# A change to a kernel

A Trainium2 kernel in raw Bass for eight cores. Each change is traced through the code before it is run; then its result is given, and at the end why.

## The inputs

From the reference program:

~~~python
D_MODEL = 1024
BATCH = 1
SEQ = 1024
DEPTH = 1
CHUNK = 64
PLE_DIM = 256
RET_HEADS = 4
RET_QK_DIM = 64
RET_V_DIM = 128
RET_ROT_BASE = 10000.0
ATT_Q_HEADS = 8
ATT_KV_HEADS = 2
ATT_HEAD_DIM = 64
WINDOW = 128
WINDOW_CHUNKS = WINDOW // CHUNK
ROPE_THETA = 500000.0
ROPE_DIM = ATT_HEAD_DIM // 4
D_FF = 2816
CONV_WIDTH = 3
LN_EPS = 1e-5
RMS_EPS = 1e-6
NEG_INF = -1e30
ALPHA = (2.0 * DEPTH) ** 0.25
BETA = (8.0 * DEPTH) ** -0.25
RET_Q_W = RET_HEADS * RET_QK_DIM
RET_V_W = RET_HEADS * RET_V_DIM
ATT_Q_W = ATT_Q_HEADS * ATT_HEAD_DIM
ATT_KV_W = ATT_KV_HEADS * ATT_HEAD_DIM
IN_WIDTHS = (RET_Q_W, RET_Q_W, RET_V_W, RET_V_W, ATT_Q_W, ATT_KV_W, ATT_KV_W)
IN_SCALES = (1.0, 1.0, BETA, 1.0, 1.0, 1.0, BETA)
IN_SPLITS = tuple(int(s) for s in np.cumsum(IN_WIDTHS)[:-1])
IN_COLS = sum(IN_WIDTHS)
MIX_WIDTH = RET_V_W + ATT_Q_W
kernel_name = "hybrid_retention_swa_sink_layer"
_drawn_inputs = setup_inputs
def setup_inputs(seed: int = 0) -> dict:
    key = jax.random.key(seed)
    ks = jax.random.split(key, 16)
    def nrm(k, shape, scale):
        return jax.random.normal(k, shape, jnp.float32) * scale
    x = nrm(ks[0], (BATCH, SEQ, D_MODEL), 1.0)
    p = nrm(ks[1], (DEPTH, BATCH, SEQ, PLE_DIM), 1.0)
    positions = (jax.random.randint(ks[2], (BATCH, 1), 0, 4096, jnp.int32)
                 + jnp.arange(SEQ, dtype=jnp.int32)[None, :])
    col_scale = jnp.concatenate([jnp.full((w,), s, jnp.float32) for w, s in zip(IN_WIDTHS, IN_SCALES)])
    w_in = nrm(ks[3], (DEPTH, D_MODEL, IN_COLS), D_MODEL ** -0.5) * col_scale
    w_out = nrm(ks[4], (DEPTH, MIX_WIDTH, D_MODEL), MIX_WIDTH ** -0.5 * BETA)
    attn_sinks = nrm(ks[5], (DEPTH, ATT_Q_HEADS), 0.5)
    ln1_g = 1.0 + nrm(ks[6], (DEPTH, D_MODEL), 0.02)
    ln1_b = nrm(ks[7], (DEPTH, D_MODEL), 0.02)
    w_up = nrm(ks[8], (DEPTH, D_MODEL, 2 * D_FF), D_MODEL ** -0.5)
    conv_w = nrm(ks[9], (DEPTH, CONV_WIDTH, 2 * D_FF), CONV_WIDTH ** -0.5)
    conv_b = nrm(ks[10], (DEPTH, 2 * D_FF), 0.02)
    w_down = nrm(ks[11], (DEPTH, D_FF, D_MODEL), D_FF ** -0.5 * BETA)
    ln2_g = 1.0 + nrm(ks[12], (DEPTH, D_MODEL), 0.02)
    ln2_b = nrm(ks[13], (DEPTH, D_MODEL), 0.02)
    w_ple_gate = nrm(ks[14], (DEPTH, D_MODEL, D_MODEL), D_MODEL ** -0.5)
    w_ple_proj = nrm(ks[15], (DEPTH, PLE_DIM, D_MODEL), PLE_DIM ** -0.5)
    return {"x": x, "p": p, "positions": positions, "w_in": w_in, "w_out": w_out,
            "attn_sinks": attn_sinks, "ln1_g": ln1_g, "ln1_b": ln1_b, "w_up": w_up,
            "conv_w": conv_w, "conv_b": conv_b, "w_down": w_down, "ln2_g": ln2_g,
            "ln2_b": ln2_b, "w_ple_gate": w_ple_gate, "w_ple_proj": w_ple_proj}
def setup_inputs(seed=0):
    import zlib
    import numpy as np
    out = dict(_drawn_inputs(seed))
    spreads = {}
    factors = {'attn_sinks': 8.0,
     'ln1_g': 2.9,
     'ln1_b': 3.079,
     'conv_b': 7.234,
     'ln2_g': 3.214,
     'ln2_b': 3.055}
    for name, (base, spread) in spreads.items():
        noise = np.random.default_rng([zlib.crc32(name.encode()), seed]).standard_normal(out[name].shape)
        drawn = base * np.exp(spread * noise) if base else spread * noise
        out[name] = __import__('jax').numpy.asarray(drawn.astype(out[name].dtype))
    for name, factor in factors.items():
        out[name] = (out[name] * factor).astype(out[name].dtype)
    return out
~~~

## The kernel

This version passes the check below. Parts that the changes do not touch are left out, as marked.

~~~python
import itertools
import numpy as np
import concourse.bass as bass
from concourse import mybir
from contextlib import ExitStack
P = 128
CORES = 8
TOKENS = 1024
MODEL = 1024
NK = MODEL // P
CHUNK = 64
RET_HEADS, RET_QK, RET_V = 4, 64, 128
PAIRS = RET_HEADS // 2
Q_HEADS, KV_HEADS, HEAD = 8, 2, 64
GROUP = Q_HEADS // KV_HEADS
FF = 2816
NF = FF // P
ROPE_DIM = HEAD // 4
HALF_R, HALF_A = RET_QK // 2, ROPE_DIM // 2
ALPHA = 2.0 ** 0.25
LN_EPS, RMS_EPS = 1e-5, 1e-6
HALO = 2
QW = P + HALO
WIN = 2 * P
Q0 = WIN - QW
PRE_T = TOKENS // P - 2
W = 512
MASKED = -1e30
WARM_UP = 8
ANGLE_MAGIC = 1.5 * 2.0 ** 23
TWO_PI = (6.28125, 1.9340515136718750e-3, 1.2551362e-6)
PI_BELOW = 3.1415925
A_PERM_R, A_PERM_A = 0, P
A_FREQ_R, A_FREQ_A = 2 * P, 2 * P + 1
A_FREQ_PRE = 2 * P + 2
A_END = A_FREQ_PRE + HALF_R
B_QDEC = 0
B_KDEC = B_QDEC + PAIRS * QW
B_KDEC_PRE = B_KDEC + RET_HEADS
B_SDEC = B_KDEC_PRE + PRE_T * RET_HEADS
B_IDENT = B_SDEC + PAIRS
B_DECAY = B_IDENT + P
B_DECAY_H = B_DECAY + RET_HEADS * P
B_END = B_DECAY_H + RET_HEADS * HALO
C_PREV_MASK, C_HALO_KEEP = 0, 1
S_SINK, S_SINK_H, S_LN1 = 2, 6, 8
S_END = S_LN1 + 2 * NK
UNIT = 2048
SLOTS = 14
PREVIOUS = ["xT0", "xT1", "xT2", "x0", "x1", "x2"]
OTHERS = ["xw", "rk_hi", "x0_hi", "x1_hi", "x2_hi", "kx"]
GATES = 4
UNITS = ["rk", "xw", "rk_hi", "akv", "rq", "aq0", "aq1", "rg0", "rg1", "rv0", "rv1", "xT0", "xT1", "xT2", "x0", "x0_hi",
         "x1", "x1_hi", "x2", "x2_hi", "ple", "kx", "out0", "out1", "out2", "out3"]
LEAD = ["rk", "akv"]
LEAD_CUTS = {"rk": (0, 1, 2, 4, 6, NK), "xw": (0, 1, 2, 4, 6, NK), "akv": (0, 2, 4, 6, NK)}
SLOT = {"akv": 0, "rq": 1, "aq0": 2, "aq1": 3, "rg0": 4, "rg1": 5, "xT0": 6, "xT1": 7, "rk": 8, "rv0": 9, "rv1": 10,
        "rk_hi": 11, "xw": 12, "xT2": 13, "x0": 0, "x1": 1, "x2": 2, "x0_hi": 3, "x1_hi": 4, "x2_hi": 5, "kx": 6, "ple": 7,
        "out0": 8, "out1": 11, "out2": 13, "out3": 3}
TURNS = [4, 5, 1, 2, 0, 6, 9, 10, 8, 11]
GATE_HI = [12, 7, 13, 3]
# ... lines 62 to 64 left out
GATE_PARTS = 4
GATE_FROM = 4
# ... lines 67 to 74 left out
SHARED = [u for u in UNITS if u not in PREVIOUS + OTHERS + LEAD]
def build(nc, lead, xw, x_units, w_units, cst_a_in, cst_q_in, cst_b_in, small_in, pos_in, conv_in, ln2, pT_in, out):
    fp32, f32r = mybir.dt.float32, mybir.dt.float32r
    ALU, ACT, AX = mybir.AluOpType, mybir.ActivationFunctionType, mybir.AxisListType
    ctx = ExitStack()
    with ctx:
        offsets = {}
        place = {"next": nc.sbuf_base + (-nc.sbuf_base) % 64}
        def sb(name, shape, dt=fp32):
            t = nc.alloc_sbuf_tensor_at(name, [P] + list(shape), dt, offset=place["next"])
            offsets[t.name] = place["next"]
            size = 4 * int(np.prod(shape))
            place["next"] += size + (-size) % 32
            assert place["next"] <= nc.sbuf_top, name
            return t
        def over(name, first, shape, dt=fp32):
            return nc.alloc_sbuf_tensor_at(name, [P] + list(shape), dt, offset=offsets[first.name])
        def sem(name):
            return ctx.enter_context(nc.semaphore(name))
# ... lines 94 to 97 left out
        cst_a, cst_b = sb("cst_a", [A_END]), sb("cst_b", [B_END])
        small = sb("small", [S_END])
        conv = sb("conv", [NF, 8])
        ones_rms, ones_ln, alpha_ident = sb("ones_rms", [P]), sb("ones_ln", [P]), sb("alpha_ident", [P])
        minus_half, eps_rms, eps_ln = sb("minus_half", [1]), sb("eps_rms", [1]), sb("eps_ln", [1])
# ... lines 103 to 112 left out
        N_TRIG = 2 * WIN + PRE_T * HALF_R
# ... lines 114 to 116 left out
        rk_raw, rq_raw, aq_raw, ak_raw = (sb("rk_raw", [PAIRS, WIN]), sb("rq_raw", [PAIRS, QW]),
                                          sb("aq_raw", [GROUP, QW]), sb("ak_raw", [WIN]))
# ... lines 119 to 135 left out
        probs, probs_h = sb("probs", [2, 4, P]), sb("probs_h", [KV_HEADS, P])
        probsT, probsT_h = sb("probsT", [2, 4, P]), sb("probsT_h", [KV_HEADS, GROUP * HALO])
        stat = sb("stat", [3, 6, 4])
        y_sq, y_normed, y_rstd = sb("y_sq", [2, 2 * QW]), sb("y_normed", [2, 2 * QW]), sb("y_rstd", [2, 2 * QW])
        k_tables = over("k_tables", y_sq, [2, PRE_T, RET_HEADS, HALF_R])
        assert offsets[y_sq.name] + 4 * 2 * PRE_T * RET_HEADS * HALF_R <= place["next"]
        cos_k, sin_k = k_tables[:, 0, :, :, :], k_tables[:, 1, :, :, :]
        place["end"], place["next"] = place["next"], first_half
        conv_ab, g_ff = sb("conv_ab", [2, 2, P]), sb("g_ff", [2, P])
        g_hi, g_lo = sb("g_hi", [4, P], f32r), sb("g_lo", [4, P], f32r)
        down_hi, down_lo = sb("down_hi", [3, MODEL], f32r), sb("down_lo", [3, MODEL], f32r)
        gains = sb("gains", [2, MODEL])
        bn, mean = sb("bn", [2, 6]), sb("mean", [2])
        var2, rstd2 = sb("var2", [1]), sb("rstd2", [1])
# ... lines 150 to 155 left out
        ident = cst_b[:, B_IDENT:B_DECAY]
# ... lines 157 to 165 left out
        trig_r = (cos[:, 0:WIN], sin[:, 0:WIN])
        trig_a = (cos[:, WIN:2 * WIN], sin[:, WIN:2 * WIN])
        trig_pre = tuple(t[:, 2 * WIN:N_TRIG].rearrange("p (t f) -> p t f", t=PRE_T) for t in (cos, sin))
        banks = [ctx.enter_context(nc.psum_tensor(f"bank{j}", [P, W], fp32)) for j in range(8)]
        def bank(j):
            return banks[j][:, :]
        U_BANK, D_BANK, T_BANK, GATE_BANK = ((6, 7), (0, 2)), (3, 1), (6, 7), (0, 2, 3)
        OUT_BANK, GROUPS = (0, 7, 6), (slice(0, 3), slice(3, 6), slice(6, NK))
        PIECES = (slice(0, W), slice(W, W + W // 2), slice(W + W // 2, 2 * W))
        def before(u):
            return next((v for v in reversed(UNITS[:UNITS.index(u)]) if SLOT[v] == SLOT[u]), None)
        landed = {u: sum(SLOT[v] == SLOT[u] and v not in OTHERS + LEAD for v in UNITS[:n + 1])
                  for n, u in enumerate(UNITS)}
        def unit(u, shape, buffer=slots):
            t = buffer[SLOT[u]][:, :]
            return t.rearrange("p (a b) -> p a b", a=shape[0]) if len(shape) == 2 else \
                t.rearrange("p (a b c) -> p a b c", a=shape[0], b=shape[1])
        unit_in = [sem(f"unit_in{j}") for j in range(SLOTS)]
        lead_in = {u: [sem(f"{u}_in{j}") for j in range(len(c) - 1)] for u, c in LEAD_CUTS.items()}
        cst_a_s, cst_q_s, cst_b_s, pos_s, small_s, conv_s, pT_s, gains_s = (
            sem(n) for n in ("cst_a", "cst_q", "cst_b", "pos", "small", "conv", "pT", "gains"))
        out_s = sem("out")
        filled = sem("filled")
        angle_s, sine_s = sem("angle"), sem("sine")
        proj_rk, proj_ak, proj_rq, proj_aq, proj_v, proj_rg = (
            sem("proj_" + n) for n in ("rk", "ak", "rq", "aq", "v", "rg"))
        raw_rk, raw_ak, raw_rq, raw_aq = (sem("raw_" + n) for n in ("rk", "ak", "rq", "aq"))
        swap_rk, swap_ak, swap_rq, swap_aq = (sem("swap_" + n) for n in ("rk", "ak", "rq", "aq"))
        rot_rk, rot_ak, rot_rq, rot_aq = (sem("rot_" + n) for n in ("rk", "ak", "rq", "aq"))
        v_s, v_even_s, silu_s = sem("v"), sem("v_even"), sem("silu")
        rk_hi_s, rk_lo_s, xT_lo_s, x_lo_s, x_hi_s = (
            sem(n) for n in ("rk_hi", "rk_lo", "xT_lo", "x_lo", "x_hi"))
        pre_proj, pre_read, pre_rot, k_hi_s, k_lo_s = (sem(n) for n in ("pre_proj", "pre_read", "pre_rot", "k_hi", "k_lo"))
        kprev_T, kprev_s = sem("kprev_T"), sem("kprev")
        r_score, r_decayed = sem("r_score"), sem("r_decayed")
# ... lines 201 to 217 left out
        FILLS = 8
        GATE_TASKS = GATES * GATE_PARTS
        def gate_part(q):
            return q // GATE_PARTS, slice(q % GATE_PARTS * (UNIT // GATE_PARTS),
                                          (q % GATE_PARTS + 1) * (UNIT // GATE_PARTS))
        def wait_unit(engine, u):
            engine.wait_ge(unit_in[SLOT[u]], 16 * landed[u])
        def lead_tile(u, j):
            a, b = LEAD_CUTS[u][j:j + 2]
            return slots[SLOT[u]][:, a * WIN:b * WIN]
        def lead_part(u, j):
            a, b = LEAD_CUTS[u][j:j + 2]
            flat, at = (xw, 0) if u == "xw" else (lead, LEAD.index(u) * P * UNIT)
            return flat[at + a * P * WIN:at + b * P * WIN].rearrange("(p c) -> p c", p=P)
        def last_use(u):
            kind = u.rstrip("0123456789")
            j = int(u[len(kind):] or 0)
            return {"rk": (pre_proj, PRE_T), "rk_hi": (pre_proj, PRE_T), "xw": (l_x, 1),
                    "akv": (proj_v, 1), "rq": (proj_rq, 1), "aq": (proj_aq, j + 1), "rg": (proj_rg, j + 1),
                    "rv": (st_done, 1), "kx": (st_done, 1),
                    "xT": (pre_proj, 2 * j + 2),
                    "x": (kx_done, NK), "x0_hi": (kx_done, NK), "x1_hi": (kx_done, NK), "x2_hi": (kx_done, NK),
                    "out": (o_done, (1, 2, 2, 3)[j % 4]), "ple": (ple_done, 1),
                    "up": (u_done, 2 * j + 2), "down": (down_lo_s, 2 * j + 2)}[kind]
        block = ctx.enter_context(nc.Block())
        @block.sync
        def _(sp):
            def load(u):
                if before(u):
                    sp.wait_ge(*last_use(before(u)))
                src = x_units[PREVIOUS.index(u)] if u in PREVIOUS else w_units[SHARED.index(u)]
                sp.dma_start(slots[SLOT[u]][:, :], src).then_inc(unit_in[SLOT[u]], 16)
            for j in range(len(LEAD_CUTS["rk"]) - 1):
                sp.dma_start(lead_tile("rk", j), lead_part("rk", j)).then_inc(lead_in["rk"][j], 16)
                if j == 1:
                    sp.dma_start(posi[:, :], pos_in).then_inc(pos_s, 16)
                if j == 2:
                    sp.dma_start(cst_a[:, :], cst_a_in).then_inc(cst_a_s, 16)
            for j in (0, 2):
                sp.dma_start(lead_tile("akv", j), lead_part("akv", j)).then_inc(lead_in["akv"][j], 16)
            load("rq")
            sp.dma_start(cst_b[:, 0:B_IDENT], cst_q_in).then_inc(cst_q_s, 16)
            for u in ("aq0", "aq1", "rg0", "rg1"):
                load(u)
            sp.dma_start(small[:, :], small_in).then_inc(small_s, 16)
            sp.dma_start(cst_b[:, B_IDENT:B_END], cst_b_in).then_inc(cst_b_s, 16)
            for u in UNITS[UNITS.index("rv0"):UNITS.index("ple")]:
                if u not in OTHERS:
                    load(u)
            sp.dma_start(pT[:, :, :], pT_in).then_inc(pT_s, 16)
            sp.dma_start(conv[:, :, :], conv_in).then_inc(conv_s, 16)
            load("ple")
            for u in UNITS[UNITS.index("out0"):]:
                if u == f"up{NF // 2}":
                    sp.wait_ge(l_mean, 1)
                    sp.dma_start(gains[:, :, :], ln2).then_inc(gains_s, 16)
                load(u)
            for n, cols in enumerate(PIECES):
                sp.wait_ge(gt_add, n + 1)
                sp.dma_start(out[:, cols], o[:, cols]).then_inc(out_s, 16)
            sp.wait_ge(out_s, 16 * len(PIECES))
        @block.tensor
        def _(pe):
            mm = nc.tensor.matmul
            def three(dst, a_hi, a_lo, b_hi, b_lo, first, last):
                mm(dst, a_hi, b_hi, start=first, stop=False)
                mm(dst, a_hi, b_lo, start=False, stop=False)
                return mm(dst, a_lo, b_hi, start=False, stop=last)
            def columns(dst, w, x):
                for k in range(NK):
                    last = mm(dst, w(k), x(k), start=k == 0, stop=k == NK - 1)
                return last
            def tokens(dst, x, w):
                for k in range(NK):
                    last = mm(dst, x(k), w(k), start=k == 0, stop=k == NK - 1)
                return last
            def window(k):
                return xT[:, k, :]
            def queries(k):
                return xT[:, k, Q0:WIN]
            pe.wait_ge(filled, 1)
            for _ in range(WARM_UP):
                mm(bank(6)[:, 0:P], ones_rms[:, :], ones_rms[:, :], start=True, stop=True)
            def lead_piece(u, k):
                if k in LEAD_CUTS[u]:
                    pe.wait_ge(lead_in[u][LEAD_CUTS[u].index(k)], 16)
            rk_w, akv_w = unit("rk", (NK, 256)), unit("akv", (NK, 256))
            RK_BANK = (0, 7)
# ... lines 306 to 313 left out
            for k in range(NK):
# ... lines 315 to 318 left out
                for b in range(2):
                    last = mm(bank(2)[:, b * P:(b + 1) * P], xT[:, k, b * P:(b + 1) * P], akv_w[:, k, P:2 * P],
                              start=k == 0 and b == 0, stop=k == NK - 1 and b == 1, skip_group_check=True)
            last.then_inc(proj_v, 1)
            def project(u, dst, done, between=None):
                wait_unit(pe, u)
                w = unit(u, (NK, 256))
                for n in range(2):
                    last = columns(dst[:, n * QW:(n + 1) * QW], lambda k: w[:, k, n * P:(n + 1) * P], queries)
                    if n == 0 and between is not None:
                        between()
                last.then_inc(done, 1)
            pe.wait_ge(cst_a_s, 16)
            perm_r, perm_a = cst_a[:, A_PERM_R:A_PERM_A], cst_a[:, A_PERM_A:A_FREQ_R]
            pe.wait_ge(raw_rk, 2)
            mm(bank(3), perm_r, rk_raw[:, :, :].rearrange("p n t -> p (n t)"), start=True, stop=True)\
                .then_inc(swap_rk, 1)
            def swap_k():
                pe.wait_ge(raw_ak, 1)
                mm(bank(5)[:, 0:WIN], perm_a, ak_raw[:, :], start=True, stop=True).then_inc(swap_ak, 1)
            def swap_r():
                pe.wait_ge(raw_rq, 1)
                mm(bank(0)[:, 0:2 * QW], perm_r, rq_raw[:, :, :].rearrange("p n t -> p (n t)"), start=True,
                   stop=True).then_inc(swap_rq, 1)
            def swap_q(j):
                pe.wait_ge(raw_aq, j + 1)
                mm(bank((1, 4)[j])[:, 0:2 * QW], perm_a, aq_raw[:, 2 * j:2 * j + 2, :].rearrange("p n t -> p (n t)"),
                   start=True, stop=True).then_inc(swap_aq, 1)
            project("rq", bank(4), proj_rq, swap_k)
            project("aq0", bank(6), proj_aq, swap_r)
            project("aq1", bank(7), proj_aq, lambda: swap_q(0))
            pe.wait_ge(rot_ak, 1)
            project("rg0", bank(5), proj_rg, lambda: swap_q(1))
            project("rg1", bank(6), proj_rg)
            def att_scores():
                pe.wait_ge(rot_rq, 1)
                pe.wait_ge(rot_aq, 2)
                pe.wait_ge(v_s, 1)
                for e in range(2):
                    dst = bank(1 + e).rearrange("p (c g k) -> p c g k", c=2, g=KV_HEADS)
                    runs = [(0, P, CHUNK), (CHUNK, CHUNK, CHUNK)] if e == 0 else [(0, P, P)]
                    for cp in range(2):
                        for at, key, size in runs:
                            last = mm(dst[:, cp, :, at:at + size],
                                      aqT[:, e, 2 * cp:2 * cp + 2, :].rearrange("p c i -> p (c i)"),
                                      akT[:, :, key:key + size], start=True, stop=True)
                    last.then_inc(a_score, 1)
                mm(bank(0)[0:GROUP * HALO, 0:2 * P].rearrange("p (g k) -> p g k", g=KV_HEADS),
                   aqT_h[:, :, :].rearrange("p c i -> p (c i)"), akT[:, :, 0:P], start=True, stop=True)\
                    .then_inc(a_score, 1)
            rv_w = [unit(f"rv{p}", (NK, 256)) for p in range(PAIRS)]
            for b in range(2):
                pe.wait_ge(rot_rk, 1) if b == 0 else pe.wait_ge(rot_aq, 2)
                for p in range(PAIRS):
                    wait_unit(pe, f"rv{p}")
# ... lines 374 to 378 left out
                last.then_inc(proj_v, 1)
            def transpose(dst, src, rows=P):
                return nc.tensor.transpose(dst, src, ident[0:rows, 0:rows])
            pe.wait_ge(cst_b_s, 16)
# ... lines 383 to 392 left out
            PRE_BANK = (7, 0)
            for t in range(PRE_T):
                if t == 0:
                    pe.wait_ge(raw_aq, 2)
                    pe.wait_ge(rk_lo_s, 1)
                elif t == 1:
# ... lines 399 to 460 left out
            def retention_out(h):
                return bank(1 + h // 2)[:, (h % 2) * QW:(h % 2 + 1) * QW]
            def values_of(block, h):
                return rv[:, block, h * RET_V:(h + 1) * RET_V]
# ... lines 465 to 480 left out
            OUT_TILES = [range(g.start, g.stop) for g in GROUPS]
            def out_part(n, heads, first, last):
                for k in heads:
                    for m in OUT_TILES[n]:
                        w = unit(f"out{m // 2}", (NK, 256))
                        i = m - OUT_TILES[n][0]
                        ins = mm(bank(OUT_BANK[n])[:, i * QW:(i + 1) * QW], w[:, k, (m % 2) * P:(m % 2 + 1) * P],
                                 mixT[:, k, :], start=first and k == heads[0] and i == 0,
                                 stop=last and k == heads[-1] and m == OUT_TILES[n][-1], skip_group_check=True)
                return ins
# ... lines 491 to 505 left out
            out_part(1, range(4, 5), True, False)
            pe.wait_ge(filled, FILLS)
            for p in range(PAIRS):
                pe.wait_ge(r_sq, p + 1)
                mm(bank(3 + 2 * p)[:, 0:2 * QW], ones_rms[:, :], y_sq[:, p, :], start=True, stop=True).then_inc(r_ms, 1)
            out_part(1, range(5, NK), False, False)
            wait_unit(pe, "out3")
            out_part(2, range(4, NK), True, False)
            mean_dst = bank(4)[:, 0:QW]
            def mean_part(heads, last):
                for k in heads:
                    ins = mm(mean_dst, w_mean[:, k, :], mixT[:, k, :], start=False, stop=last and k == heads[-1])
                return ins
# ... lines 519 to 525 left out
            pe.wait_ge(r_mix, 2)
            mean_part(range(2, 4), True).then_inc(l_mean, 1)
            for n in range(3):
                out_part(n, range(2, 4), False, True).then_inc(o_done, 1)
            for n in range(3):
                pe.wait_ge(l_sq, n + 1)
# ... lines 532 to 556 left out
            def down(f):
                pe.wait_ge(down_lo_s, f + 1)
                pe.wait_ge(g_hi_s, f + 1)
                def high(half):
                    cols = slice(half * W, (half + 1) * W)
                    mm(bank(D_BANK[half]), g_hi[:, f % 4, :], down_hi[:, f % 3, cols], start=f == 0, stop=False)
                    mm(bank(D_BANK[half]), g_hi[:, f % 4, :], down_lo[:, f % 3, cols], start=False, stop=False)
                    if f == 0:
                        for k in range(4 * half, 4 * half + 4):
                            mm(bank(D_BANK[half])[:, (k % 4) * P:(k % 4 + 1) * P], hT[:, k, HALO:QW],
                               alpha_ident[:, :], start=False, stop=False)
                def low(half):
                    cols = slice(half * W, (half + 1) * W)
                    if half == 0:
                        pe.wait_ge(g_lo_s, f + 1)
                    return mm(bank(D_BANK[half]), g_lo[:, f % 4, :], down_hi[:, f % 3, cols], start=False,
                              stop=f == NF - 1)
# ... lines 574 to 618 left out
        def _(act):
            A = nc.scalar.activation
            steps = {"n": 0}
            def copy(dst, src):
                return A(dst, src, ACT.Copy)
            def split_hi(dst, u):
                act.wait_ge(unit_in[SLOT[u]], 16 * landed[u])
                return copy(dst, slots[SLOT[u]][:, :])
            for j in range(len(LEAD_CUTS["xw"]) - 1):
                act.dma_start(lead_tile("xw", j), lead_part("xw", j)).then_inc(lead_in["xw"][j], 16)
            for j in (1, 3):
                act.dma_start(lead_tile("akv", j), lead_part("akv", j)).then_inc(lead_in["akv"][j], 16)
            act.wait_ge(filled, 1)
            copy(newton[:, 0:P], ones_rms[:, :])
            for n in range(PAIRS):
                act.wait_ge(proj_rk, n + 1)
                copy(rk_raw[:, n, :], bank((0, 7)[n])[:, 0:WIN]).then_inc(raw_rk, 1)
            copy(rk_hi, slots[SLOT["rk"]][:, :]).then_inc(rk_hi_s, 1)
            act.wait_ge(angle_s, 1)
            A(sin[:, :], sin[:, :], ACT.Sin).then_inc(sine_s, 1)
            A(cos[:, :], cos[:, :], ACT.Sin, scale=0.5).then_inc(sine_s, 1)
            act.wait_ge(proj_ak, 1)
            copy(ak_raw[:, :], bank(1)[:, 0:WIN]).then_inc(raw_ak, 1)
            act.wait_ge(proj_v, 1)
            copy(av[:, :, :].rearrange("p b e -> p (b e)"), bank(2)[:, 0:256]).then_inc(v_s, 1)
            act.wait_ge(proj_rq, 1)
            copy(rq_raw[:, :, :].rearrange("p n t -> p (n t)"), bank(4)[:, 0:2 * QW]).then_inc(raw_rq, 1)
            for j in range(2):
                act.wait_ge(proj_aq, j + 1)
                copy(aq_raw[:, 2 * j:2 * j + 2, :].rearrange("p n t -> p (n t)"), bank(6 + j)[:, 0:2 * QW])\
                    .then_inc(raw_aq, 1)
            for j in range(PRE_T // 2):
                split_hi(tall_hi[f"xT{j}"], f"xT{j}").then_inc(x_hi_s, 1)
            def flat_split(j):
                act.wait_ge(*last_use(before(f"x{j}_hi")))
                split_hi(flat_hi[f"x{j}"], f"x{j}").then_inc(x_hi_s, 1)
            def exps(n, src, dst, rows, blocks):
                act.wait_ge(a_max, n + 1)
                for b in range(blocks):
                    A(dst[0:rows, b, :], src[0:rows, b * P:(b + 1) * P], ACT.Exp, bias=stat[0:rows, n, 1, b:b + 1],
                      scale=HEAD ** -0.5, accum_out=stat[0:rows, n, 2, b:b + 1])
                A(stat[0:rows, n, 4, 0:blocks], stat[0:rows, n, 3, 0:blocks], ACT.Exp).then_inc(a_exp, 1)
# ... lines 661 to 670 left out
            for j in range(2):
                act.wait_ge(proj_rg, j + 1)
                A(gate_r[:, 2 * j:2 * j + 2, :].rearrange("p n t -> p (n t)"), bank(5 + j)[:, 0:2 * QW], ACT.Silu)\
                    .then_inc(silu_s, 1)
# ... lines 675 to 683 left out
            for e in range(2):
                copy(mixT[:, 4:8, HALO + e * CHUNK:HALO + (e + 1) * CHUNK],
                     bank(4)[:, e * 256:(e + 1) * 256].rearrange("p (c i) -> p c i", c=GROUP))
            copy(mixT[:, 4:8, 0:HALO], bank(5)[:, 0:8].rearrange("p (c i) -> p c i", c=GROUP)).then_inc(a_mix, 1)
            def take_kx(k):
                act.wait_ge(kx_done, k + 1)
                copy(kx[:, k, :], bank((7, 0)[k % 2])[:, 0:256]).then_inc(kx_s, 1)
# ... lines 691 to 701 left out
            def rsqrt(y, v, eps):
                A(y, v, ACT.Ln, bias=eps).then_inc(act_s, 1)
                steps["n"] += 1
                act.wait_ge(act_s, steps["n"])
                return A(y, y, ACT.Exp, scale=-0.5)
            act.wait_ge(filled, FILLS)
            for p in range(PAIRS):
                act.wait_ge(r_ms, p + 1)
# ... lines 710 to 720 left out
            def down_split(f):
                if f % 2 == 0:
                    wait_unit(act, f"down{f // 2}")
                if f >= 3:
                    act.wait_ge(d_done, f - 2)
                copy(down_hi[:, f % 3, :], unit(f"down{f // 2}", (2, MODEL))[:, f % 2, :]).then_inc(down_hi_s, 1)
            def conv_first(f, part):
                act.wait_ge(u_done, 2 * f + part + 1)
                if f >= 2 and part == 0:
                    act.wait_ge(g_mul, f - 1)
                par = conv[:, f, part * 4:part * 4 + 4]
                A(conv_ab[:, f % 2, part, :], bank(U_BANK[f % 2][part])[:, HALO:QW], ACT.Identity,
                  scale=par[:, 2:3], bias=par[:, 3:4]).then_inc(c_init, 1)
            def gate_high(q):
                j, cols = gate_part(q)
                wait_unit(act, f"gate{j}")
                copy(gate_hi[j][:, cols], slots[SLOT[f"gate{j}"]][:, cols]).then_inc(gate_hi_s, 1)
# ... lines 738 to 747 left out
            act.wait_ge(n_rstd, 1)
            A(diag[:, :], ident, ACT.Identity, scale=rstd2[:, :]).then_inc(n_diag, 1)
            for half in range(2):
                act.wait_ge(n_T, half + 1)
# ... lines 752 to 757 left out
        def _(dve):
            V = nc.vector
            steps = {"n": 0}
            def own(ins):
                ins.then_inc(dve_s, 1)
                steps["n"] += 1
            def settle():
                dve.wait_ge(dve_s, steps["n"])
            def split_lo(dst, src, hi):
                return V.tensor_tensor(dst, src, hi.bitcast(fp32), ALU.subtract)
            def unit_lo(u, hi):
                return split_lo(parts[SLOT[u]][:, :], slots[SLOT[u]][:, :], hi)
            dve.wait_ge(pos_s, 16)
            dve.wait_ge(cst_a_s, 16)
            own(V.tensor_copy(pos[:, :], posi[:, :]))
            settle()
# ... lines 774 to 798 left out
            dve.wait_ge(rk_hi_s, 1)
            split_lo(rk_lo, slots[SLOT["rk"]][:, :], rk_hi).then_inc(rk_lo_s, 1)
            dve.wait_ge(sine_s, 2)
            own(V.tensor_tensor(cos[:, :], cos[:, :], cos[:, :], ALU.mult))
            settle()
            own(V.tensor_scalar(cos[:, :], cos[:, :], -2.0, 1.0, ALU.mult, ALU.add))
            settle()
            def rotate(raw, swapped, trig, toks, n, products_read=None):
                if products_read is not None:
                    dve.wait_ge(*products_read)
                width = toks.stop - toks.start
                c, s = (t[:, toks].unsqueeze(1).to_broadcast([P, n, width]) for t in trig)
                a, b = (t[:, 0:n * width].rearrange("p (n t) -> p n t", n=n) for t in (by_cos, by_sin))
                own(V.tensor_tensor(a, raw, c, ALU.mult))
                own(V.tensor_tensor(b, swapped.rearrange("p (n t) -> p n t", n=n), s, ALU.mult))
                settle()
                return a, b
            dve.wait_ge(raw_rk, 2)
            dve.wait_ge(swap_rk, 1)
            a, b = rotate(rk_raw[:, :, :], bank(3), trig_r, slice(0, WIN), PAIRS)
            V.tensor_tensor(rkT[:, :, :], a, b, ALU.add).then_inc(rot_rk, 1)
            dve.wait_ge(raw_ak, 1)
            dve.wait_ge(swap_ak, 1)
            dve.wait_ge(filled, FILLS)
            a, b = rotate(ak_raw[:, :].unsqueeze(1), bank(5)[:, 0:WIN], trig_a, slice(0, WIN), 1, (rot_rk, 1))
            for g in range(KV_HEADS):
                rows = slice(g * HEAD, (g + 1) * HEAD)
                last = V.tensor_tensor(akT[rows, g, :], a[rows, 0, :], b[rows, 0, :], ALU.add)
            last.then_inc(rot_ak, 1)
            dve.wait_ge(cst_q_s, 16)
            def tables(view, c):
                shape = [P, PRE_T, RET_HEADS, HALF_R]
                return V.tensor_tensor(view, c.unsqueeze(2).to_broadcast(shape),
                                       k_decay_pre.unsqueeze(3).to_broadcast(shape), ALU.mult)
            own(tables(cos_k, trig_pre[0]))
            own(tables(sin_k, trig_pre[1]))
            dve.wait_ge(raw_rq, 1)
            dve.wait_ge(swap_rq, 1)
            a, b = rotate(rq_raw[:, :, :], bank(0)[:, 0:2 * QW], trig_r, slice(Q0, WIN), PAIRS, (rot_ak, 1))
            own(V.tensor_tensor(rq_rot[:, :, :], a, b, ALU.add))
            settle()
            for s in range(2):
                rows = slice(s * RET_QK, (s + 1) * RET_QK)
                last = V.tensor_tensor(rqT[rows, :, s, :], rq_rot[rows, :, :], q_decay[rows, :, :], ALU.mult)
            last.then_inc(rot_rq, 1)
            for j in range(2):
                dve.wait_ge(raw_aq, j + 1)
                dve.wait_ge(swap_aq, j + 1)
                a, b = rotate(aq_raw[:, 2 * j:2 * j + 2, :], bank((1, 4)[j])[:, 0:2 * QW], trig_a, slice(Q0, WIN), 2,
                              (rot_aq, 1) if j else None)
                V.tensor_tensor(aqT_h[:, 2 * j:2 * j + 2, :], a[:, :, 0:HALO], b[:, :, 0:HALO], ALU.add)
                for e in range(2):
                    cols = slice(HALO + e * CHUNK, HALO + (e + 1) * CHUNK)
                    last = V.tensor_tensor(aqT[:, e, 2 * j:2 * j + 2, :], a[:, :, cols], b[:, :, cols], ALU.add)
                last.then_inc(rot_aq, 1)
            def tall_lo(j):
                dve.wait_ge(x_hi_s, j + 1)
                unit_lo(f"xT{j}", tall_hi[f"xT{j}"]).then_inc(xT_lo_s, 1)
            def flat_lo(j):
                dve.wait_ge(x_hi_s, PRE_T // 2 + j + 1)
                unit_lo(f"x{j}", flat_hi[f"x{j}"]).then_inc(x_lo_s, 1)
            tall_lo(0)
            tall_lo(1)
            def att_max(n, scores, snk, rows, blocks):
                s = scores[0:rows, :].rearrange("p (b k) -> p b k", k=P)
                top, neg, rest = (stat[0:rows, n, j, 0:blocks] for j in (0, 1, 3))
                own(V.reduce_max(top, s, AX.X))
                settle()
                own(V.scalar_tensor_tensor(out=top, in0=top, scalar=HEAD ** -0.5, in1=snk, op0=ALU.mult, op1=ALU.max))
                settle()
                own(V.tensor_tensor(rest, snk, top, ALU.subtract))
                settle()
                V.tensor_scalar(neg, top, -1.0, None, ALU.mult).then_inc(a_max, 1)
            def att_normalise(n, dst, rows, blocks):
                dve.wait_ge(a_exp, n + 1)
                total = stat[0:rows, n, 5, 0:blocks]
                own(V.tensor_tensor(total, stat[0:rows, n, 2, 0:blocks], stat[0:rows, n, 4, 0:blocks], ALU.add))
                settle()
                own(V.reciprocal(total, total))
                settle()
                V.tensor_tensor(dst, dst, total.unsqueeze(2).to_broadcast([rows, blocks, P]), ALU.mult)\
                    .then_inc(a_prob, 1)
# ... lines 881 to 897 left out
            def pre_lo(t):
                dve.wait_ge(k_hi_s, t + 1)
                split_lo(k_lo[:, t, :], k_pre[:, t, :], k_hi[:, t, :]).then_inc(k_lo_s, 1)
# ... lines 901 to 922 left out
            V.tensor_tensor(k_prev[:, :].rearrange("p (n d) -> p n d", n=RET_HEADS),
                            bank(3)[:, 0:256].rearrange("p (n d) -> p n d", n=RET_HEADS),
                            k_decay.unsqueeze(2).to_broadcast([P, RET_HEADS, RET_QK]), ALU.mult).then_inc(kprev_s, 1)
            dve.wait_ge(r_score, 1)
            V.tensor_tensor(score[:, :, :], bank(1).rearrange("p (h i) -> p h i", h=RET_HEADS), decayT, ALU.mult)\
# ... lines 928 to 931 left out
            def row_sums(j):
                wait_unit(dve, f"out{j}")
                own(V.reduce_sum(w_sums[:, j, :], unit(f"out{j}", (NK, 256)), AX.X))
# ... lines 935 to 953 left out
            def refine(y, v, eps, tmp):
                own(V.scalar_tensor_tensor(out=tmp, in0=y, scalar=-0.5, in1=y, op0=ALU.mult, op1=ALU.mult))
                settle()
                own(V.scalar_tensor_tensor(out=tmp, in0=v, scalar=eps, in1=tmp, op0=ALU.add, op1=ALU.mult))
                settle()
                own(V.scalar_tensor_tensor(out=y, in0=tmp, scalar=1.5, in1=y, op0=ALU.add, op1=ALU.mult))
                settle()
# ... lines 961 to 982 left out
            def by_tile(x):
                return x.unsqueeze(2).to_broadcast([P, NK, HALO])
# ... lines 985 to 1000 left out
            def down_rest(f):
                dve.wait_ge(down_hi_s, f + 1)
                split_lo(down_lo[:, f % 3, :], unit(f"down{f // 2}", (2, MODEL))[:, f % 2, :], down_hi[:, f % 3, :])\
                    .then_inc(down_lo_s, 1)
            def conv_taps(f, part):
                dve.wait_ge(c_init, 2 * f + part + 1)
                par = conv[:, f, part * 4:part * 4 + 4]
                c = conv_ab[:, f % 2, part, :]
                for back in (1, 2):
                    u = bank(U_BANK[f % 2][part])[:, HALO - back:QW - back]
                    last = V.scalar_tensor_tensor(out=c, in0=u, scalar=par[:, 2 - back:3 - back], in1=c, op0=ALU.mult,
                                                  op1=ALU.add)
                    if back == 1:
                        own(last)
                        settle()
                last.then_inc((c_a, c_done)[part], 1)
# ... lines 1017 to 1029 left out
            def gate_low(q):
                j, cols = gate_part(q)
                dve.wait_ge(gate_hi_s, q + 1)
                split_lo(parts[SLOT[f"gate{j}"]][:, cols], slots[SLOT[f"gate{j}"]][:, cols], gate_hi[j][:, cols])\
                    .then_inc(gate_lo_s, 1)
# ... lines 1035 to 1046 left out
            settle()
            V.tensor_scalar(var2[:, :], mean[:, 1:2], LN_EPS, None, ALU.add).then_inc(n_var, 1)
            dve.wait_ge(gains_s, 16)
            for half in range(2):
# ... lines 1051 to 1071 left out
        def _(pool):
            G = nc.gpsimd
            fills = [(ones_rms[:, :], 1.0 / RET_V), (akT[:, :, :], 0.0), (rqT[:, :, :, :], 0.0),
                     (ones_ln[:, :], 1.0 / MODEL), (minus_half[:, :], -0.5),
                     (eps_rms[:, :], RMS_EPS), (eps_ln[:, :], LN_EPS)]
            for dst, value in fills:
                G.memset(dst, value).then_inc(filled, 1)
            pool.wait_ge(cst_b_s, 16)
            G.tensor_scalar(alpha_ident[:, :], ident, ALPHA, None, ALU.mult).then_inc(filled, 1)
            pool.wait_ge(filled, FILLS)
            def split_lo(dst, src, hi):
                return G.tensor_tensor(dst, src, hi.bitcast(fp32), ALU.subtract)
            def unit_lo(u, hi):
                return split_lo(parts[SLOT[u]][:, :], slots[SLOT[u]][:, :], hi)
            pool.wait_ge(v_s, 1)
            G.tensor_copy(v_even[0:CHUNK, :], av[0:CHUNK, 1, :]).then_inc(v_even_s, 1)
            G.tensor_copy(v_even[CHUNK:P, :], av[CHUNK:P, 0, :]).then_inc(v_even_s, 1)
            pool.wait_ge(v_even_s, 2)
            pool.wait_ge(n_var, 1)
            G.tensor_tensor(rstd2[:, :], var2[:, :], minus_half[:, :], ALU.pow).then_inc(n_rstd, 1)
def constants():
    a = np.zeros((P, A_END), np.float64)
    d = np.arange(P) % RET_QK
    swap_r = np.arange(P) - d + (d + HALF_R) % RET_QK
    swap_a = np.arange(P) - d + np.where(d < ROPE_DIM, (d + HALF_A) % ROPE_DIM, d)
    a[swap_r, A_PERM_R + np.arange(P)] = 1.0
    a[swap_a, A_PERM_A + np.arange(P)] = 1.0
    ret = 10000.0 ** -(np.arange(HALF_R, dtype=np.float32) * np.float32(1 / (HALF_R - 1))).astype(np.float64)
    att = 500000.0 ** -(np.arange(HALF_A, dtype=np.float32) / HALF_A).astype(np.float64)
    a[:, A_FREQ_R] = np.where(d < HALF_R, -1.0, 1.0) * ret[d % HALF_R]
    a[:, A_FREQ_A] = np.where(d < ROPE_DIM, np.where(d < HALF_A, -1.0, 1.0) * att[d % HALF_A], 0.0)
    a[:, A_FREQ_PRE:A_END] = ret
    gamma = 1.0 - 2.0 ** (-5.0 - np.arange(RET_HEADS))
    scale = RET_QK ** -0.5
    b = np.zeros((P, B_END), np.float64)
    b[:, B_IDENT:B_DECAY] = np.eye(P)
    i, j = np.arange(P)[None, :], np.arange(P)[:, None]
    same, later = i // CHUNK == j // CHUNK, i // CHUNK > j // CHUNK
    in_query = np.concatenate([np.arange(P - HALO, P), np.arange(P)])
    to_state = PRE_T * P - 1.0 - np.arange(PRE_T * P).reshape(PRE_T, P).T
    for h, g in enumerate(gamma):
        decay = np.where(same, g ** np.abs(i - j), np.where(later, g ** np.maximum(i - j, 0), 0.0))
        decay = decay * g ** -(i + 1.0) * scale
        b[:, B_DECAY + h * P:B_DECAY + (h + 1) * P] = decay
        b[:, B_DECAY_H + h * HALO:B_DECAY_H + (h + 1) * HALO] = decay[:, P - HALO:P]
        p, s = divmod(h, 2)
        b[s * RET_QK:(s + 1) * RET_QK, B_QDEC + p * QW:B_QDEC + (p + 1) * QW] = g ** (in_query + 1.0)
        b[s * RET_QK:(s + 1) * RET_QK, B_SDEC + p] = g ** P
        b[:, B_KDEC + h] = g ** (P - 1.0 - np.arange(P)) * scale
        b[:, B_KDEC_PRE + h:B_SDEC:RET_HEADS] = g ** to_state * scale
    return a.astype(np.float32), b.astype(np.float32)
def kernel(x, p, positions, w_in, w_out, attn_sinks, ln1_g, ln1_b, w_up, conv_w, conv_b,
# ... lines 1124 to 1131 left out
    def by_partition(w):
        return w.reshape(-1, P, w.shape[1]).transpose(1, 0, 2).reshape(P, -1)
    heads = np.arange(Q_HEADS * HEAD).reshape(KV_HEADS, GROUP, HEAD).transpose(1, 0, 2).reshape(-1)
    aq = w_in[:, 1536 + heads]
# ... lines 1136 to 1146 left out
    def cut(w, u):
        return np.concatenate([w[:, i * WIN:j * WIN].reshape(-1) for i, j in itertools.pairwise(LEAD_CUTS[u])])
# ... lines 1149 to 1155 left out
    cst_a, cst_b = constants()
# ... lines 1157 to 1162 left out
    ln2 = a(np.tile(np.stack([np.asarray(t)[0] for t in (ln2_g, ln2_b)]), (P, 1, 1)))
# ... lines 1164 to 1167 left out
    for c in range(CORES):
        t0 = c * P
        before, window = x_all[t0:t0 + PRE_T * P], x_all[t0 + PRE_T * P:t0 + front + P]
        x_units = [by_partition(before[j * 256:(j + 1) * 256].T) for j in range(PRE_T // 2)] + \
                  [by_partition(before[j * 256:(j + 1) * 256]) for j in range(PRE_T // 2)]
        core = np.zeros((P, 2), np.float32)
        core[:, C_PREV_MASK], core[:, C_HALO_KEEP] = (MASKED, 0.0) if c == 0 else (0.0, 1.0)
        in_maps.append({
# ... lines 1176 to 1178 left out
            "pos_in": a(np.concatenate([np.tile(pos_all[t0 + PRE_T * P:t0 + front + P], (P, 1)),
# ... lines 1180 to 1184 left out
    args = {n: nc.dram_tensor(n, t.shape, mybir.dt.from_np(t.dtype), kind="ExternalInput").ap()
            for n, t in in_maps[0].items()}
    args["out"] = nc.dram_tensor("out", (P, MODEL), mybir.dt.float32, kind="ExternalOutput").ap()
# ... lines 1188 to 1191 left out
~~~

## The check

Each version is built for the chip and then run in the instruction-level simulator with its race detector on. The run must end, and the outputs must be finite and agree with the reference within bounds. A version can fail by a data race, a semaphore race, a deadlock, NaN or inf, wrong values, a read of memory that it has not written, or a refusal by the build. The simulator fills memory that was never written with NaN and refuses most reads of bytes that still belong to an earlier tile. The race detector takes semaphore waits and drains, with what follows from them, as order. Queue order serves between TensorE's matmuls and transposes, except in the row-tile case below; on another engine it does not order a compute instruction's write after an earlier compute instruction's read, whatever the distance. It also counts as data races, when nothing orders them, two engines on one PSUM bank and 32-partition quadrant, reads included; two matmuls from different row tiles of one tiling mode into one bank and quadrant; and two Pool instructions in which different Q7 cores both read or both write the same 16 partitions, the cores being counted from each operand's start partition. A wait on an engine's compute instruction covers its earlier compute instructions. Most reads of SBUF or PSUM bytes last written under another tensor's name are refused, padding included.

## Change 1, to the kernel above

~~~diff
--- before.py
+++ after.py
@@ -30,9 +30,7 @@
 ANGLE_MAGIC = 1.5 * 2.0 ** 23
 TWO_PI = (6.28125, 1.9340515136718750e-3, 1.2551362e-6)
 PI_BELOW = 3.1415925
-A_PERM_R, A_PERM_A = 0, P
-A_FREQ_R, A_FREQ_A = 2 * P, 2 * P + 1
-A_FREQ_PRE = 2 * P + 2
+A_FREQ_R, A_FREQ_A, A_FREQ_PRE = 0, 1, 2
 A_END = A_FREQ_PRE + HALF_R
 B_QDEC = 0
 B_KDEC = B_QDEC + PAIRS * QW
@@ -140,6 +138,10 @@
         k_tables = over("k_tables", y_sq, [2, PRE_T, RET_HEADS, HALF_R])
         assert offsets[y_sq.name] + 4 * 2 * PRE_T * RET_HEADS * HALF_R <= place["next"]
         cos_k, sin_k = k_tables[:, 0, :, :, :], k_tables[:, 1, :, :, :]
+        swapped = over("swapped", probs, [2 * WIN + WIN + (PAIRS + GROUP) * QW])
+        rk_sw, ak_sw = swapped[:, 0:2 * WIN], swapped[:, 2 * WIN:3 * WIN]
+        rq_sw = swapped[:, 3 * WIN:3 * WIN + PAIRS * QW]
+        aq_sw = [swapped[:, 3 * WIN + (PAIRS + 2 * j) * QW:3 * WIN + (PAIRS + 2 * j + 2) * QW] for j in range(2)]
         place["end"], place["next"] = place["next"], first_half
         conv_ab, g_ff = sb("conv_ab", [2, 2, P]), sb("g_ff", [2, P])
         g_hi, g_lo = sb("g_hi", [4, P], f32r), sb("g_lo", [4, P], f32r)
@@ -185,7 +187,7 @@
         cst_a_s, cst_q_s, cst_b_s, pos_s, small_s, conv_s, pT_s, gains_s = (
             sem(n) for n in ("cst_a", "cst_q", "cst_b", "pos", "small", "conv", "pT", "gains"))
         out_s = sem("out")
-        filled = sem("filled")
+        filled, alpha_s = sem("filled"), sem("alpha")
         angle_s, sine_s = sem("angle"), sem("sine")
         proj_rk, proj_ak, proj_rq, proj_aq, proj_v, proj_rg = (
             sem("proj_" + n) for n in ("rk", "ak", "rq", "aq", "v", "rg"))
@@ -320,35 +322,18 @@
                     last = mm(bank(2)[:, b * P:(b + 1) * P], xT[:, k, b * P:(b + 1) * P], akv_w[:, k, P:2 * P],
                               start=k == 0 and b == 0, stop=k == NK - 1 and b == 1, skip_group_check=True)
             last.then_inc(proj_v, 1)
-            def project(u, dst, done, between=None):
+            def project(u, dst, done):
                 wait_unit(pe, u)
                 w = unit(u, (NK, 256))
                 for n in range(2):
                     last = columns(dst[:, n * QW:(n + 1) * QW], lambda k: w[:, k, n * P:(n + 1) * P], queries)
-                    if n == 0 and between is not None:
-                        between()
                 last.then_inc(done, 1)
-            pe.wait_ge(cst_a_s, 16)
-            perm_r, perm_a = cst_a[:, A_PERM_R:A_PERM_A], cst_a[:, A_PERM_A:A_FREQ_R]
+            project("rq", bank(4), proj_rq)
+            project("aq0", bank(6), proj_aq)
             pe.wait_ge(raw_rk, 2)
-            mm(bank(3), perm_r, rk_raw[:, :, :].rearrange("p n t -> p (n t)"), start=True, stop=True)\
-                .then_inc(swap_rk, 1)
-            def swap_k():
-                pe.wait_ge(raw_ak, 1)
-                mm(bank(5)[:, 0:WIN], perm_a, ak_raw[:, :], start=True, stop=True).then_inc(swap_ak, 1)
-            def swap_r():
-                pe.wait_ge(raw_rq, 1)
-                mm(bank(0)[:, 0:2 * QW], perm_r, rq_raw[:, :, :].rearrange("p n t -> p (n t)"), start=True,
-                   stop=True).then_inc(swap_rq, 1)
-            def swap_q(j):
-                pe.wait_ge(raw_aq, j + 1)
-                mm(bank((1, 4)[j])[:, 0:2 * QW], perm_a, aq_raw[:, 2 * j:2 * j + 2, :].rearrange("p n t -> p (n t)"),
-                   start=True, stop=True).then_inc(swap_aq, 1)
-            project("rq", bank(4), proj_rq, swap_k)
-            project("aq0", bank(6), proj_aq, swap_r)
-            project("aq1", bank(7), proj_aq, lambda: swap_q(0))
-            pe.wait_ge(rot_ak, 1)
-            project("rg0", bank(5), proj_rg, lambda: swap_q(1))
+            project("aq1", bank(7), proj_aq)
+            project("rg0", bank(5), proj_rg)
+            pe.wait_ge(raw_aq, 1)
             project("rg1", bank(6), proj_rg)
             def att_scores():
                 pe.wait_ge(rot_rq, 1)
@@ -562,6 +547,7 @@
                     mm(bank(D_BANK[half]), g_hi[:, f % 4, :], down_hi[:, f % 3, cols], start=f == 0, stop=False)
                     mm(bank(D_BANK[half]), g_hi[:, f % 4, :], down_lo[:, f % 3, cols], start=False, stop=False)
                     if f == 0:
+                        pe.wait_ge(alpha_s, 1)
                         for k in range(4 * half, 4 * half + 4):
                             mm(bank(D_BANK[half])[:, (k % 4) * P:(k % 4 + 1) * P], hT[:, k, HALO:QW],
                                alpha_ident[:, :], start=False, stop=False)
@@ -630,23 +616,37 @@
                 act.dma_start(lead_tile("akv", j), lead_part("akv", j)).then_inc(lead_in["akv"][j], 16)
             act.wait_ge(filled, 1)
             copy(newton[:, 0:P], ones_rms[:, :])
+            def swap(dst, src, done, half, heads):
+                for at in heads:
+                    for a, b in ((at, at + half), (at + half, at)):
+                        act.dma_start(dst[a:a + half, :], src[b:b + half, :]).then_inc(done, 16)
+            BLOCKS = (0, RET_QK)
             for n in range(PAIRS):
                 act.wait_ge(proj_rk, n + 1)
                 copy(rk_raw[:, n, :], bank((0, 7)[n])[:, 0:WIN]).then_inc(raw_rk, 1)
+            act.wait_ge(raw_rk, 2)
+            swap(rk_sw, rk_raw[:, :, :].rearrange("p n t -> p (n t)"), swap_rk, HALF_R, BLOCKS)
             copy(rk_hi, slots[SLOT["rk"]][:, :]).then_inc(rk_hi_s, 1)
             act.wait_ge(angle_s, 1)
             A(sin[:, :], sin[:, :], ACT.Sin).then_inc(sine_s, 1)
             A(cos[:, :], cos[:, :], ACT.Sin, scale=0.5).then_inc(sine_s, 1)
             act.wait_ge(proj_ak, 1)
             copy(ak_raw[:, :], bank(1)[:, 0:WIN]).then_inc(raw_ak, 1)
+            act.wait_ge(raw_ak, 1)
+            act.wait_ge(filled, FILLS)
+            swap(ak_sw, ak_raw[:, :], swap_ak, HALF_A, BLOCKS)
             act.wait_ge(proj_v, 1)
             copy(av[:, :, :].rearrange("p b e -> p (b e)"), bank(2)[:, 0:256]).then_inc(v_s, 1)
             act.wait_ge(proj_rq, 1)
             copy(rq_raw[:, :, :].rearrange("p n t -> p (n t)"), bank(4)[:, 0:2 * QW]).then_inc(raw_rq, 1)
+            act.wait_ge(raw_rq, 1)
+            swap(rq_sw, rq_raw[:, :, :].rearrange("p n t -> p (n t)"), swap_rq, HALF_R, BLOCKS)
             for j in range(2):
                 act.wait_ge(proj_aq, j + 1)
                 copy(aq_raw[:, 2 * j:2 * j + 2, :].rearrange("p n t -> p (n t)"), bank(6 + j)[:, 0:2 * QW])\
                     .then_inc(raw_aq, 1)
+                act.wait_ge(raw_aq, j + 1)
+                swap(aq_sw[j], aq_raw[:, 2 * j:2 * j + 2, :].rearrange("p n t -> p (n t)"), swap_aq, HALF_A, BLOCKS)
             for j in range(PRE_T // 2):
                 split_hi(tall_hi[f"xT{j}"], f"xT{j}").then_inc(x_hi_s, 1)
             def flat_split(j):
@@ -814,13 +814,13 @@
                 settle()
                 return a, b
             dve.wait_ge(raw_rk, 2)
-            dve.wait_ge(swap_rk, 1)
-            a, b = rotate(rk_raw[:, :, :], bank(3), trig_r, slice(0, WIN), PAIRS)
+            dve.wait_ge(swap_rk, 64)
+            a, b = rotate(rk_raw[:, :, :], rk_sw, trig_r, slice(0, WIN), PAIRS)
             V.tensor_tensor(rkT[:, :, :], a, b, ALU.add).then_inc(rot_rk, 1)
             dve.wait_ge(raw_ak, 1)
-            dve.wait_ge(swap_ak, 1)
+            dve.wait_ge(swap_ak, 64)
             dve.wait_ge(filled, FILLS)
-            a, b = rotate(ak_raw[:, :].unsqueeze(1), bank(5)[:, 0:WIN], trig_a, slice(0, WIN), 1, (rot_rk, 1))
+            a, b = rotate(ak_raw[:, :].unsqueeze(1), ak_sw, trig_a, slice(0, WIN), 1, (rot_rk, 1))
             for g in range(KV_HEADS):
                 rows = slice(g * HEAD, (g + 1) * HEAD)
                 last = V.tensor_tensor(akT[rows, g, :], a[rows, 0, :], b[rows, 0, :], ALU.add)
@@ -833,8 +833,8 @@
             own(tables(cos_k, trig_pre[0]))
             own(tables(sin_k, trig_pre[1]))
             dve.wait_ge(raw_rq, 1)
-            dve.wait_ge(swap_rq, 1)
-            a, b = rotate(rq_raw[:, :, :], bank(0)[:, 0:2 * QW], trig_r, slice(Q0, WIN), PAIRS, (rot_ak, 1))
+            dve.wait_ge(swap_rq, 64)
+            a, b = rotate(rq_raw[:, :, :], rq_sw, trig_r, slice(Q0, WIN), PAIRS, (rot_ak, 1))
             own(V.tensor_tensor(rq_rot[:, :, :], a, b, ALU.add))
             settle()
             for s in range(2):
@@ -843,8 +843,8 @@
             last.then_inc(rot_rq, 1)
             for j in range(2):
                 dve.wait_ge(raw_aq, j + 1)
-                dve.wait_ge(swap_aq, j + 1)
-                a, b = rotate(aq_raw[:, 2 * j:2 * j + 2, :], bank((1, 4)[j])[:, 0:2 * QW], trig_a, slice(Q0, WIN), 2,
+                dve.wait_ge(swap_aq, 64 * (j + 1))
+                a, b = rotate(aq_raw[:, 2 * j:2 * j + 2, :], aq_sw[j], trig_a, slice(Q0, WIN), 2,
                               (rot_aq, 1) if j else None)
                 V.tensor_tensor(aqT_h[:, 2 * j:2 * j + 2, :], a[:, :, 0:HALO], b[:, :, 0:HALO], ALU.add)
                 for e in range(2):
@@ -1072,13 +1072,14 @@
         def _(pool):
             G = nc.gpsimd
             fills = [(ones_rms[:, :], 1.0 / RET_V), (akT[:, :, :], 0.0), (rqT[:, :, :, :], 0.0),
-                     (ones_ln[:, :], 1.0 / MODEL), (minus_half[:, :], -0.5),
+                     (swapped[:, :], 0.0), (ones_ln[:, :], 1.0 / MODEL), (minus_half[:, :], -0.5),
                      (eps_rms[:, :], RMS_EPS), (eps_ln[:, :], LN_EPS)]
             for dst, value in fills:
                 G.memset(dst, value).then_inc(filled, 1)
+            pool.wait_ge(filled, FILLS)
             pool.wait_ge(cst_b_s, 16)
-            G.tensor_scalar(alpha_ident[:, :], ident, ALPHA, None, ALU.mult).then_inc(filled, 1)
-            pool.wait_ge(filled, FILLS)
+            G.tensor_scalar(alpha_ident[:, :], ident, ALPHA, None, ALU.mult).then_inc(alpha_s, 1)
+            pool.wait_ge(alpha_s, 1)
             def split_lo(dst, src, hi):
                 return G.tensor_tensor(dst, src, hi.bitcast(fp32), ALU.subtract)
             def unit_lo(u, hi):
@@ -1092,10 +1093,6 @@
 def constants():
     a = np.zeros((P, A_END), np.float64)
     d = np.arange(P) % RET_QK
-    swap_r = np.arange(P) - d + (d + HALF_R) % RET_QK
-    swap_a = np.arange(P) - d + np.where(d < ROPE_DIM, (d + HALF_A) % ROPE_DIM, d)
-    a[swap_r, A_PERM_R + np.arange(P)] = 1.0
-    a[swap_a, A_PERM_A + np.arange(P)] = 1.0
     ret = 10000.0 ** -(np.arange(HALF_R, dtype=np.float32) * np.float32(1 / (HALF_R - 1))).astype(np.float64)
     att = 500000.0 ** -(np.arange(HALF_A, dtype=np.float32) / HALF_A).astype(np.float64)
     a[:, A_FREQ_R] = np.where(d < HALF_R, -1.0, 1.0) * ret[d % HALF_R]
~~~

### Trace

**Step 1. Hunks in order.**
- Constants: the two permutation blocks leave `cst_a`; the frequencies now start at column 0 and `A_END` is 34.
- Buffers: `swapped` is laid over `probs` and cut into `rk_sw`, `ak_sw`, `rq_sw` and `aq_sw`.
- Semaphores: `alpha_s` is added.
- PE: the permutation matmuls into banks 3, 5, 0, 1 and 4 go, with the waits on `cst_a_s`, `raw_ak`, `raw_rq`, `raw_aq` 2 and `rot_ak`. `raw_rk` 2 and `raw_aq` 1 remain at new places.
- `down`: a wait on `alpha_s`.
- ACT: `swap` issues four DMAs per call, with +16 on each.
- DVE: the swapped operand is in SBUF and the counts become 64 and 64(j+1).
- Pool: a memset of `swapped` is added as the fourth fill; alpha increments `alpha_s`.
- `constants()`: the permutation rows go.

**Step 2. Do the constants still fit?** `A_END` = 2 + 32 = 34, and `a` is built with `A_END` columns, so the frequency writes at 0, 1 and 2:34 fit. The only printed readers of the permutations were the removed matmuls. This closes on `a[:, A_FREQ_PRE:A_END] = ret`.

**Step 3. Does `swapped` overrun or overwrite something live?** Its length is 512 + 256 + 6·130 = 1548 words, or 6192 bytes. `probs` holds 4096 bytes, `probs_h` 1024 and `probsT` 4096, so the overlay ends 1072 bytes into `probsT`, short of `stat` and `k_tables`. `exps` writes `probs` only after `act.wait_ge(a_max, n + 1)`, and DVE increments `a_max` after all `rotate` calls, whose products are settled. The copies into `probsT` lie in left-out lines. Any early user of these bytes in left-out lines cannot be judged.

**Step 4. Are the swaps the right permutation?** For `HALF_R` = 32 and `at` = 0, the pairs are rows 0:32 from 32:64 and rows 32:64 from 0:32. `at` = 64 covers 64:96 and 96:128. For `HALF_A` = 8, rows 0:16 and 64:80 are swapped. The remaining rows of `ak_sw` and `aq_sw` hold the zero fill. The old matrix copied those rows, but `A_FREQ_A` is 0.0 there, which makes the sine factor zero. Values agree, provided that the fill comes first for these views.

**Step 5. Are the DMA sources complete?** Each call follows a wait on the copy: `act.wait_ge(raw_rk, 2)`, `act.wait_ge(raw_ak, 1)`, `act.wait_ge(raw_rq, 1)` and `act.wait_ge(raw_aq, j + 1)`. The sources and destinations are SBUF and the ACT queue may issue plain DMAs. The sources are sound.

**Step 6. Is each destination ordered after its fill?** The fills are now, in order: `ones_rms` (1), `akT` (2), `rqT` (3), `swapped` (4), `ones_ln` (5), `minus_half` (6), `eps_rms` (7), `eps_ln` (8). Eight memsets match `FILLS = 8`.

The fourth writes all 128 partitions and all 1548 columns. ACT's sequence from its first wait to the first swap is `act.wait_ge(filled, 1)`, the copy to `newton`, `act.wait_ge(proj_rk, 1)`, a copy, `act.wait_ge(proj_rk, 2)`, a copy, `act.wait_ge(raw_rk, 2)`, then `swap(rk_sw, ...)`. Only fill 1 is known done. Could PE carry the knowledge? Its printed wait is also `pe.wait_ge(filled, 1)`, and `proj_rk` comes from the projection behind that; the part of that projection in left-out lines is not guessed at. `filled` at 1 says nothing of fill 4.

So four DMAs write columns 0:512 on partitions 0:128 while Pool's memset of the same bytes has no ordering against them. It is a write against a write. Timing probably puts the memset far earlier, but that is no order. `act.wait_ge(filled, FILLS)` stands after this swap, in front of `swap(ak_sw, ...)`. DVE's own wait on `FILLS` also comes after its read of `rk_sw`: `dve.wait_ge(swap_rk, 64)` and `rotate` precede `dve.wait_ge(filled, FILLS)`, so that read is equally unordered against the memset. The suspicion leads to a data race.

**Step 7. Are the later destinations ordered?** `ak_sw`, `rq_sw` and `aq_sw` are issued by ACT after `act.wait_ge(filled, FILLS)`, which orders them after the fill.

**Step 8. Are the counts sound?** `swap_rk`, `swap_ak` and `swap_rq` each receive 4 × 16 = 64 in all, so a wait at 64 needs every increment. `swap_aq` receives 128. For j = 0 DVE waits at 64. ACT issues the j = 1 DMAs after `act.wait_ge(proj_aq, 2)` and `act.wait_ge(raw_aq, 2)`; neither depends on completion of the j = 0 DMAs. PE reaches `proj_aq` 2 through `filled` 1, `raw_rk` and the loaded units only.

The Trainium skill's page on DMA bandwidth and descriptors states that two DMAs in flight sharing one semaphore can fill each other's count, and that completion is not FIFO per issuing engine. For example, three j = 0 DMAs at 48 plus one j = 1 DMA at 16 meet the wait. This is a semaphore race, and `aq_sw[0]` could be read early. It lies later in the run than step 6.

**Step 9. Do the removed PE waits leave banks open?** Bank 7: `aq1` follows `raw_rk` 2, which covers ACT's read. Bank 6: `rg1` follows `raw_aq` 1. Bank 5: `rg0` has no swap occupant any more. `att_scores` writes banks 1 and 2 after `rot_aq` 2 and `v_s`; DVE took `raw_ak` before that, which covers bank 1. Bank 0's earlier reader is covered by `raw_rk` 2. The printed reuse is ordered.

**Step 10. Does the alpha change deadlock or expose `cst_b`?** Pool waits on the eight fills, which it makes itself, then on `cst_b_s`. SP issues that DMA after `load` calls whose slots have no earlier tenant, so no cycle forms. ACT's new `FILLS` wait no longer depends on `cst_b`. PE waits `alpha_s` before reading `alpha_ident`. The rest of `down`, partly left out, is not guessed at.

**Step 11. Weighing.** Two faults stand. The first met is the unordered pair of the memset of `swapped` and the `rk_sw` DMAs, present on every schedule because no printed wait connects them. The shared `swap_aq` count is second. The forecast is a data race report, with the semaphore race as the main alternative.

Verdict before the run: it fails with a data race (chance of passing: 4 in 100).

### Result

The version failed with a data race.

~~~text
RaceCondition: Single-core race (core 0)
WRITE(swapped_134) without proper synchronization with prior op WRITE(swapped_134) which is Pool instruction #8, but this WRITE is only synchronized with Pool instructions through #5. The current op is SDMA packets on HWDGE queue of Activation (qActDynamicHW) engines 0,1,2,3,4,5,6,7,8,9,10,11,12,13,14,15 (#7 on engine 0).
Prior Instruction I-2926 :  PL Memset out=[dt.float32@swapped_134_set:[[1548, 128], [1, 1548]]] mode=Const constant=0  update:S[filled]++1
Current Instruction I-1751 : ACT DMACopy out=[dt.float32@swapped_134_set:[[1548, 32], [1, 512]]] in=[dt.float32@rk_raw_97_set+16384:[[512, 32], [1, 512]]] queue=qActDynamicHW mode=Copy oob_is_err=True cce_op=AluOpType.bypass single_packet=False ant_dge_precooked=False  update:S[swap_rk]+=16
~~~

## Trying a fix

Step 6 found it: Pool #8 is the fourth memset, of `swapped`; ACT's `filled` 1 covers only #5, the first. The current write is the first `rk_sw` swap, so `FILLS` must be awaited before it. Step 8's shared `swap_aq` needs one semaphore per j.

~~~diff
--- before.py
+++ after.py
@@ -193,5 +193,6 @@
             sem("proj_" + n) for n in ("rk", "ak", "rq", "aq", "v", "rg"))
         raw_rk, raw_ak, raw_rq, raw_aq = (sem("raw_" + n) for n in ("rk", "ak", "rq", "aq"))
-        swap_rk, swap_ak, swap_rq, swap_aq = (sem("swap_" + n) for n in ("rk", "ak", "rq", "aq"))
+        swap_rk, swap_ak, swap_rq = (sem("swap_" + n) for n in ("rk", "ak", "rq"))
+        swap_aq = [sem(f"swap_aq{j}") for j in range(2)]
         rot_rk, rot_ak, rot_rq, rot_aq = (sem("rot_" + n) for n in ("rk", "ak", "rq", "aq"))
         v_s, v_even_s, silu_s = sem("v"), sem("v_even"), sem("silu")
@@ -626,4 +627,5 @@
                 copy(rk_raw[:, n, :], bank((0, 7)[n])[:, 0:WIN]).then_inc(raw_rk, 1)
             act.wait_ge(raw_rk, 2)
+            act.wait_ge(filled, FILLS)
             swap(rk_sw, rk_raw[:, :, :].rearrange("p n t -> p (n t)"), swap_rk, HALF_R, BLOCKS)
             copy(rk_hi, slots[SLOT["rk"]][:, :]).then_inc(rk_hi_s, 1)
@@ -634,5 +636,4 @@
             copy(ak_raw[:, :], bank(1)[:, 0:WIN]).then_inc(raw_ak, 1)
             act.wait_ge(raw_ak, 1)
-            act.wait_ge(filled, FILLS)
             swap(ak_sw, ak_raw[:, :], swap_ak, HALF_A, BLOCKS)
             act.wait_ge(proj_v, 1)
@@ -647,5 +648,5 @@
                     .then_inc(raw_aq, 1)
                 act.wait_ge(raw_aq, j + 1)
-                swap(aq_sw[j], aq_raw[:, 2 * j:2 * j + 2, :].rearrange("p n t -> p (n t)"), swap_aq, HALF_A, BLOCKS)
+                swap(aq_sw[j], aq_raw[:, 2 * j:2 * j + 2, :].rearrange("p n t -> p (n t)"), swap_aq[j], HALF_A, BLOCKS)
             for j in range(PRE_T // 2):
                 split_hi(tall_hi[f"xT{j}"], f"xT{j}").then_inc(x_hi_s, 1)
@@ -844,5 +845,5 @@
             for j in range(2):
                 dve.wait_ge(raw_aq, j + 1)
-                dve.wait_ge(swap_aq, 64 * (j + 1))
+                dve.wait_ge(swap_aq[j], 64)
                 a, b = rotate(aq_raw[:, 2 * j:2 * j + 2, :], aq_sw[j], trig_a, slice(Q0, WIN), 2,
                               (rot_aq, 1) if j else None)
~~~

All swaps now follow the eight memsets, and DVE's read of `rk_sw` inherits that order through `swap_rk` 64. Pool makes the fills without waiting, so no cycle forms. Each `aq` semaphore totals exactly 64, at the price of one more semaphore. The remaining risk is a left-out line that uses the bytes under `swapped` early or that relied on a removed PE wait; the printed bank reuse looks ordered, so a pass is likelier. Chance of passing: 79 in 100.

The patched version passed the check.

The run confirms the two mends together, not each alone, and the patched version was not run on a chip. It cures the fault and keeps the DMA swaps. "`FILLS` must be awaited" overstates: `filled` 4 would do, so the first swap gives up its overlap with the last four memsets. That #5 is the first memset is likely, not printed. No other printed place needs mending.

## Why change 1 failed

The rule is in the check's text: semaphore waits and drains, with what follows from them, make order. Before the change `filled` 1 was enough, as the swapped rows came from a matmul into bank 3, which no memset touched. The Trainium skill's architecture page adds that engines run in parallel and synchronize only through semaphores, so a chip could lose swapped values to a late memset; it is probably early in practice.

The trace in hindsight. The forecast was right, and step 6 decided it. Recounted: 512 + 256 + 780 = 1548 words, 6192 bytes, 1072 past `probs` and `probs_h`; `A_END` 34; eight fills.

Step 8's shared `swap_aq` (48 + 16 = 64) is not settled by this message, as the run stopped earlier; the code and the DMA page support it. The patched version does not have it: `swap_aq[0]` and `swap_aq[1]` each receive 64. Its run leaves no checker objection to steps 3, 9 and 10; step 3 left the unseen `probsT` copies open, and step 6 the unseen part of the projection.

To carry over. When a DMA's destination is newly prefilled by a memset on another engine, find that memset's place in the fill count and check that the first DMA, not only later ones, is ordered after it, by a wait of its issuer or by what such a wait carries. When two batches of DMAs share one semaphore, check that the second batch's increments are ordered after the first batch's wait or after all the increments that this wait counts.
